# A change to a kernel

A Trainium2 kernel in Tile. Each change is traced through the code before it is run; then its result is given, and at the end why.

## The inputs

From the reference program:

~~~python
D_MODEL = 1024
BATCH = 1
SEQ = 2048
DEPTH = 1
DEC_BATCH = 8
DEC_SEQ = 4
PAST_LEN = 2048
PAGE_SIZE = 128
ATT_HEAD_DIM = 64
ATT_HEADS = (D_MODEL // 2) // ATT_HEAD_DIM
ATT_KV_HEADS = ATT_HEADS // 4
ATT_GROUP = ATT_HEADS // ATT_KV_HEADS
ATT_WIDTH = ATT_HEADS * ATT_HEAD_DIM
WINDOW = 128
NUM_BUCKETS = 32
MAX_DISTANCE = 128
HG_KEY = 128
HG_VAL = 128
HG_HEADS = (D_MODEL // 2) // HG_VAL
HG_WIDTH = HG_HEADS * HG_VAL
HG_FDIM = HG_HEADS * HG_KEY
HG_CHUNK = 64
MIX_WIDTH = ATT_WIDTH + HG_WIDTH
D_FF = ((8 * D_MODEL // 3 + 127) // 128) * 128
CONV_W = 3
RMS_EPS = 1e-6
SPLITS = (ATT_WIDTH, ATT_KV_HEADS * ATT_HEAD_DIM, ATT_KV_HEADS * ATT_HEAD_DIM,
          HG_FDIM, HG_FDIM, HG_WIDTH, HG_WIDTH)
PROJ_WIDTH = sum(SPLITS)
SPLIT_IDX = [sum(SPLITS[:i + 1]) for i in range(len(SPLITS) - 1)]
kernel_name = 'hymba_swa_sink_hgrn2_convffn_step'
_first_inputs = setup_inputs
_narrow_inputs = setup_inputs
~~~

The reference program's inputs, by name, type and shape:

~~~text
x_prompt: float32 [1, 2048, 1024]
x_sample: float32 [8, 4, 1024]
cache_k_win: float32 [1, 8, 128, 2, 64]
cache_v_win: float32 [1, 8, 128, 2, 64]
state_hgrn: float32 [1, 8, 4, 128, 128]
state_conv: float32 [1, 8, 2, 2816]
norm1_g: float32 [1, 1024]
w_in: float32 [1, 1024, 2816]
attn_sinks: float32 [1, 8]
rel_bias: float32 [32, 8]
lb_gamma: float32 [2, 512]
attn_out_g: float32 [1, 512]
hg_out_g: float32 [1, 512]
w_out: float32 [1, 1024, 1024]
norm2_g: float32 [1, 1024]
w_ffn_in: float32 [1, 1024, 5632]
conv_w: float32 [1, 3, 2816]
conv_b: float32 [1, 2816]
w_ffn_out: float32 [1, 2816, 1024]
final_g: float32 [1024]
~~~

## The kernel

This version passes the check below. Parts that the changes do not touch are left out, as marked.

~~~python
from bisect import insort
from contextlib import ExitStack, contextmanager
import numpy as np
import concourse.bass as bass
import concourse.tile as tile
from concourse import mybir
from concourse._compat import with_exitstack
F32 = mybir.dt.float32
F32R = mybir.dt.float32r
I32 = mybir.dt.int32
U8 = mybir.dt.uint8
BF16 = mybir.dt.bfloat16
AF = mybir.ActivationFunctionType
ALU = mybir.AluOpType
AX = mybir.AxisListType
P = 128
NMASK = 5 * 64 + 128
SEQ = 2048
NS = 32
KT = 8
NH = 4
DFF = 2816
NFF = DFF // P
EPS = 1e-6
NEG = -1.0e30
LEVELS = (64, 32, 16, 8, 4)
STAGES = ('vaq0123gG', 'av0q123gG', 'aqv0123gG', 'avq0123gG')
UNITS = {"v": (6, 7, 8, 9), "a": (0, 1), "q": (2, 3, 4, 5), "0": (10, 11), "1": (12, 13), "2": (14, 15), "3": (16, 17), "g": (18, 19), "G": (20, 21)}
A_ORDER = [[u for c in stages for u in UNITS[c]] for stages in STAGES]
MIX_ORDER = (4, 5, 0, 1, 2, 3, 6, 7)
XTRA = 544
QS = 2
TQ = [512, 512, 544, 512]
BLK = [[(0, 512)], [(0, 512)], [(0, 272), (272, 272)], [(0, 512)]]
TF = [512, 528]
CH = [[(0, 512)], [(0, 264), (264, 264)]]
AHEAD1 = 10
FI_ORDER = [(j, p) for j in range(AHEAD1) for p in (1, 2)]
for _j in range(NFF):
# ... lines 40 to 43 left out
NKP = NFF // 2
FO_ORDER = [(1, 5, 6, 3, 7, 2, 4), (1, 6, 7, 4, 5, 3, 2)]
V_N1, V_N2, V_NF, V_AG, V_HG, V_LB, V_CW, V_CB, V_SK, V_SR = 0, 8, 16, 24, 28, 32, 40, 106, 128, 136
V_N = 137
C_ID, C_M1 = 0, 128
C_N = 144
ENG = {mybir.EngineType.PE, mybir.EngineType.DVE, mybir.EngineType.Activation}
@with_exitstack
def hybrid_step(ctx, tc, ins, outs):
    nc = tc.nc
    LOOK, STEP, WAHEAD, FAHEAD, YAHEAD = 10, 2, 3, 6, 4
    WINDOW, GAP, AHEAD, PEN, SWITCH = 1.0, 0.2, 0.0, 8.0, 1.3
    P_EVAC, P_W, P_SIDE, P_N, P_A, P_H, P_FIN, P_START = 2.0, 1.0, 0.5, 0.8, 0.2, 0.1, 0.0, 1.5
    RESERVE = {"xx": 5}
    U_MIX = 6
    IDLE, OVER = 0.5, 0.1
    P_B = 1.0
    DGAP, SGAP = 0.5, -1.0
    NSUM, NORM, MIX = "23gG", "3gG", "G"
    clk = {"pe": 0.0, "act": 0.0, "dve": 0.0, "pool": 0.0, "sp": 0.0, "link": 0.0}
    wrote, used = {}, {}
    psum = set()
    nc.scalar.preload_act_table_set("natural_log_exp_and_others")
    table = ["e"]
    HOP = {("act", "dve"): 0.14, ("dve", "act"): 0.13, ("pe", "act"): 0.2, ("pe", "dve"): 0.2,
           ("dve", "pe"): 0.26, ("act", "pe"): 0.28}
    tiles, tracked, live, room, left = {}, {}, {}, {}, {}
    class Tile:
        def __init__(self, tag):
            self.tag, self.started, self.freed, self.closed = tag, False, False, False
            self.pend, self.writers = [], 0
    class Lane:
        def __init__(self, prio, background=False, lasting=False):
            self.q, self.tiles, self.kept = [], [], set()
            self.prio, self.background, self.lasting = prio, background, lasting
    class Op:
        def __init__(self, eng, cost, outs, srcs, fn, kind):
            self.eng, self.cost, self.outs, self.srcs, self.fn, self.kind = eng, cost, outs, srcs, fn, kind
            self.lane, self.done, self.stores = None, False, eng == "dma" and any(tiles[n].tag is not None and n not in holds for n in srcs)
    lanes = []
    ctx_lane = [None]
    class Part:
        def __init__(self, ap, part):
            self.ap, self.shape, self.dtype, self.name = ap, ap.shape, ap.dtype, f"{ap.tensor.name}#{part}"
        def bitcast(self, dt):
            p = Part(self.ap.bitcast(dt), 0)
            p.name = self.name
            return p
        def rearrange(self, *args, **kw):
            p = Part(self.ap.rearrange(*args, **kw), 0)
            p.name = self.name
            return p
    class Sub(Part):
        def __init__(self, base, ap, part):
            Part.__init__(self, ap, part)
            inside[self.name] = base.tensor.name
            holds.add(base.tensor.name)
        def __getitem__(self, key):
            s = Part.__new__(Sub)
            s.ap = self.ap[key]
            s.shape, s.dtype, s.name = s.ap.shape, s.ap.dtype, self.name
            return s
    inside, holds = {}, set()
    def plain(a):
        return a.ap if isinstance(a, Part) else a
    def names(*aps):
        return [a.name if isinstance(a, Part) else a.tensor.name for a in aps if isinstance(a, Part) or hasattr(a, "tensor")]
    def tile_of(n):
        if n not in tiles:
            tiles[n] = Tile(None)
        return tiles[n]
    def alloc(pool, shape, dt, tag, name, bufs):
        t = pool.tile(shape, dt, tag=tag, name=name, bufs=bufs)
        n = t.tensor.name
        tiles[n] = Tile(tag)
        tracked.setdefault(tag, {})[n] = tiles[n]
        live.setdefault(tag, 0)
        left.setdefault(tag, [(0.0, "pe")] * bufs)
        room[tag] = bufs
        if ctx_lane[0] is not None:
            ctx_lane[0].tiles.append(n)
        return t
    def free(n, t):
        t.freed = True
        if t.started:
            live[t.tag] -= 1
            insort(left[t.tag], max(wrote.get(n, (0.0, "pe")), used.get(n, (0.0, "pe"))))
        tracked[t.tag].pop(n, None)
    def close(*ts):
        for a in ts:
            n = a if isinstance(a, str) else a.tensor.name
            t = tiles[n]
            if t.closed:
                continue
            t.closed = True
            if not t.pend and not t.freed and t.tag is not None:
                free(n, t)
    def keep(*ts):
        ctx_lane[0].kept.update(names(*ts))
    def ready_at(op):
# ... lines 144 to 160 left out
        return t
    def note(eng, cost, outs, srcs, t):
        if eng == "dma":
            clk["sp"] += 0.48
# ... lines 165 to 191 left out
        cost = op.cost
# ... lines 193 to 218 left out
    def blocked(op):
        for n in op.srcs:
            for p in tiles[n].pend:
                if p is op or not tiles[n].writers:
                    break
                if n in p.outs:
                    return True
        for n in op.outs:
            q = tiles[n].pend
            if q and q[0] is not op:
                return True
        return False
# ... lines 231 to 274 left out
    seq = [0]
    def submit(eng, cost, outs, srcs, fn, kind=None):
        srcs = srcs + [inside[n] for n in {*outs, *srcs} if n in inside]
        for n in (*outs, *srcs):
            tile_of(n)
        op = Op(eng, cost, outs, srcs, fn, kind)
        if ctx_lane[0] is None:
            b = blockers(op)
            if b:
                work(lambda: all(p.done for p in b), {p.lane for p in b})
            work(lambda: fits(op))
            while eng == "pe" and ready_at(op) > clk["pe"] + IDLE:
                p = choose(clk["pe"], until=ready_at(op))
                if p is None:
                    break
                issue(p)
            issue(op)
            return
        seq[0] += 1
        op.seq = seq[0]
        op.lane = ctx_lane[0]
        op.lane.q.append(op)
        for n in {*outs, *srcs}:
            tiles[n].pend.append(op)
            tiles[n].writers += n in outs
# ... lines 300 to 323 left out
    def poll():
        while True:
            op = choose(clk["pe"])
            if op is None:
                return
            issue(op)
    def work(done, wanted=()):
        while not done():
            op = choose(clk["pe"], wanted)
            if op is None:
                raise RuntimeError("no lane can go on: " + str({t: (live[t], room[t]) for t in live}))
            issue(op)
    @contextmanager
    def on(lane):
        old, ctx_lane[0] = ctx_lane[0], lane
        yield
        ctx_lane[0] = old
    def lay(gen, prio=0.0, background=False):
        lane = Lane(prio, background)
        with on(lane):
            for _ in gen:
                pass
        for n in lane.tiles:
            if n not in lane.kept:
                close(n)
        if lane.q:
            lanes.append(lane)
        return lane
    def drain(*ls):
        work(lambda: not any(x.q for x in ls), ls)
    evac = Lane(P_EVAC, lasting=True)
    wlane = Lane(P_W, True, True)
    side = Lane(P_SIDE, lasting=True)
    lanes += [evac, wlane, side]
    def width_of(a):
        return int(np.prod(a.shape[1:]))
    def act(out, in_, func, claim=None, **kw):
        kind = {AF.Exp: "e", AF.Ln: "e", AF.Sigmoid: "s", AF.Silu: "u"}.get(func)
        ptrs = names(kw.get("bias"), kw.get("scale"))
        submit("act", 0.19 + 0.1 * len(ptrs) + width_of(out) / 1204,
               names(out, kw.get("accum_out"), claim),
               names(in_) + ptrs, lambda: nc.scalar.activation(plain(out), plain(in_), func, **kw), kind)
    class Vector:
        def __getattr__(self, op):
            def make(*args, **kw):
                out = kw.get("out", args[0] if args else None)
                srcs = names(*args[1:], *(v for k, v in kw.items() if k not in ("out", "accum_out")))
                rate = 957
                if op in ("tensor_copy", "tensor_scalar"):
                    src = kw.get("in0", args[1] if len(args) > 1 else None)
                    rate *= 1 if src.tensor.name in psum else 2
                ptrs = len(names(kw.get("scalar"), kw.get("scalar1"), kw.get("scalar2")))
                submit("dve", 0.15 + 0.061 * ptrs + width_of(out) / rate, names(out, kw.get("accum_out")), srcs,
                       lambda: getattr(nc.vector, op)(*map(plain, args), **{k: plain(v) for k, v in kw.items()}))
            return make
    dve = Vector()
    def fill(t, v):
        submit("pool", 0.1 + width_of(t) / 1200, names(t), [], lambda: nc.gpsimd.memset(t, v))
    def mm(out, lhsT, rhs, start, stop, more=False):
        n = width_of(out)
        m = width_of(lhsT)
        submit("pe", 0.008 + n / 2296 if lhsT.dtype == F32R else max(m, n) / 571, names(out), names(lhsT, rhs),
               lambda: nc.tensor.matmul(plain(out), lhsT=plain(lhsT), rhs=plain(rhs), start=start, stop=stop,
                                        skip_group_check=more))
    def mm_rows(outs, lhsTs, rhss, start, stop):
        def both():
            for o, a, b in zip(outs, lhsTs, rhss):
                nc.tensor.matmul(plain(o), lhsT=plain(a), rhs=plain(b), start=start, stop=stop)
        submit("pe", 0.012 + width_of(outs[0]) / 2296, names(*outs), names(*lhsTs, *rhss), both)
    def tr(out, in_, identity):
        submit("pe", 0.107, names(out), names(in_, identity), lambda: nc.tensor.transpose(out, in_, identity))
    def dma(dst, src):
        submit("dma", int(np.prod(dst.shape)) * 4 / 330e3, names(dst), names(src), lambda: nc.sync.dma_start(plain(dst), plain(src)))
    cst = ctx.enter_context(tc.tile_pool(name="cst", bufs=1))
    wp = ctx.enter_context(tc.tile_pool(name="wp", bufs=2))
    xp = ctx.enter_context(tc.tile_pool(name="xp", bufs=1))
    sp = ctx.enter_context(tc.tile_pool(name="sp", bufs=1))
    pg = ctx.enter_context(tc.tile_pool(name="pg", bufs=1, space=bass.MemoryType.PSUM))
    pm = ctx.enter_context(tc.tile_pool(name="pm", bufs=1, space=bass.MemoryType.PSUM))
    dp = ctx.enter_context(tc.tile_pool(name="dp", bufs=1, space=bass.MemoryType.DRAM))
    NX, NA, NB, NL = 53, 8, 7, 5
    NRAW, NHL = 4, 6
    def xx(shape, name, dt=F32):
        return alloc(xp, shape, dt, "xx", name, NX)
    def ta(shape, name, dt=F32):
        return alloc(xp, shape, dt, "ta", name, NA)
    def tb(shape, name, dt=F32):
        return alloc(xp, shape, dt, "tb", name, NB)
    def ld(shape, name, dt=F32):
        return alloc(xp, shape, dt, "ld", name, NL)
    def bank(pool, shape, tag, name, bufs):
        t = alloc(pool, shape, F32, tag, name, bufs)
        psum.update(names(t))
        return t
    def gbank(shape, name):
        return bank(pg, shape, "g", name, 2)
    def obank(shape, name):
        return bank(pm, shape, "o", name, 2)
    def mbank(shape, name):
        return bank(pm, shape, "m", name, 4)
    ctx.enter_context(tc.manual_schedule(engines=ENG))
    def small(shape, name, bufs=4):
        return alloc(sp, shape, F32, "s_" + name, name, bufs)
    def hilo(src, hi, lo):
        act(hi, src, AF.Copy)
        dve.tensor_tensor(out=lo, in0=src, in1=hi.bitcast(F32), op=ALU.subtract)
    order = []
    for half in range(2):
# ... lines 432 to 441 left out
    wlow = {(name, u): dp.tile([P, 1024], F32, tag=f"low_{name}{u}", name=f"low_{name}{u}")
            for name, n in (("w_in", len(A_ORDER[0])), ("w_out", KT)) for u in range(n)}
    def load_unit(i, name, u, q):
# ... lines 445 to 447 left out
        if q == 0:
            act(hi, raw, AF.Copy, claim=lo)
            dve.tensor_tensor(out=lo, in0=raw, in1=hi.bitcast(F32), op=ALU.subtract)
            dma(wlow[name, u], lo.bitcast(F32))
        else:
            dma(lo.bitcast(F32), wlow[name, u])
            act(hi, raw, AF.Copy)
        close(raw)
        return hi, lo
    def split_w(i, src, n=512):
        hl = alloc(wp, [P, 1024], F32R, "hl", f"wp{i}", NHL)
        act(hl[:, 0:n], src, AF.Copy)
        dve.tensor_tensor(out=hl[:, n:2 * n], in0=src, in1=hl[:, 0:n].bitcast(F32), op=ALU.subtract)
        return hl[:, 0:n], hl[:, n:2 * n]
    def sums_of(j):
        (_, a1, b1), _, (s2,) = wraw[j]
        dve.tensor_tensor(out=a1, in0=a1, in1=s2, op=ALU.add)
        dve.tensor_tensor(out=b1, in0=b1, in1=s2, op=ALU.subtract)
        close(s2)
    def load_fi(i, j, p):
        def raw(c):
            t = alloc(wp, [P, 1024], F32, "raw", f"wr{i}{c}", NRAW)
            parts = [Sub(t, t[:, 512 * z:512 * z + 512], z) for z in range(2)]
            for z in range(2):
                dma(parts[z], ins["w_fi"][2 * j + c][:, 512 * z:512 * z + 512])
            return t, *parts
# ... lines 474 to 510 left out
    def load_fo(i, p, k, half):
        o, n = (0, 512) if half is None else (256 * half, 256)
        raw = alloc(wp, [P, n], F32, "raw", f"wr{i}", NRAW)
        if p in (1, 2, 4):
            o += 512 * (p == 4)
            dma(raw, ins["w_fo"][k + NKP * (p != 1)][:, o:o + n])
        else:
            dma(raw, fo_sum[k][:, {5: 0, 7: 1, 3: 2, 6: 3}[p], o:o + n])
        w = split_w(i, raw, n)
        close(raw)
        return w
    fo_sum = [dp.tile([P, 4, 512], F32, tag=f"fos{k}", name=f"fos{k}") for k in range(NKP)]
# ... lines 523 to 535 left out
    def prefetch(upto):
        while wnext["load"] < min(upto, len(order)):
            i = wnext["load"]
            name, u, n = order[i]
            with on(wlane):
                if name == "fi":
                    wtiles[i] = load_fi(i, u, n)
                elif name == "fo":
                    wtiles[i] = load_fo(i, u, *n)
                else:
                    wtiles[i] = load_unit(i, name, u, n)
            wnext["load"] += 1
    def take(name, u, width):
        i = wnext["take"]
        assert order[i][:2] == (name, u), (order[i], name, u)
        ahead = WAHEAD if name[0] == "w" else FAHEAD
        prefetch(i + ahead)
        wnext["take"] += 1
        return tuple(t.rearrange("p (k f) -> p k f", f=width) for t in wtiles[i])
    def done(n=None):
        upto = wnext["take"] if n is None else wnext["done"] + n
        while wnext["done"] < upto:
            close(*names(*wtiles.pop(wnext["done"])))
            wnext["done"] += 1
    def gemm(out, terms, first=True, last=True, more=False):
        n = 3 * len(terms)
        i = 0
        for wh, wl, xh, xl in terms:
            for a, b in ((wh, xh), (wh, xl), (wl, xh)):
                mm(out, lhsT=a, rhs=b, start=(first and i == 0), stop=(last and i == n - 1), more=more)
                i += 1
                if i % STEP == 0:
                    poll()
    def tick():
        i = wnext["take"]
        prefetch(i + (WAHEAD if i < len(order) and order[i][0][0] == "w" else FAHEAD))
        poll()
    PARTS = [(0, 128), (128, 128), (256, 256)]
    xraw = []
    vec = cst.tile([P, V_N], F32, tag="vec", name="vec")
# ... lines 576 to 588 left out
    con = cst.tile([P, C_N], F32, tag="con", name="con")
    dma(con, ins["con"])
    ident = con[:, C_ID:C_ID + P]
    reset = cst.tile([P, XTRA], BF16, tag="reset", name="reset")
# ... lines 593 to 595 left out
    ones = cst.tile([P, P], F32, tag="ones", name="ones")
    fill(ones, 1.0)
    epsc = cst.tile([P, 1], F32, tag="epsc", name="epsc")
    fill(epsc, EPS)
    def rms_rstd(acc, width, dim, name, pieces):
        r = tb([P, width], f"rs_{name}")
        for o, n in pieces:
            ps = mbank([P, n], f"ss_{name}")
            mm(ps, lhsT=ones, rhs=acc[:, o:o + n], start=True, stop=True)
            act(r[:, o:o + n], ps, AF.Ln, scale=1.0 / dim, bias=epsc)
            act(r[:, o:o + n], r[:, o:o + n], AF.Exp, scale=-0.5)
        return r
    def add_square(acc, x, name):
        t = (xx if acc is None and name not in ("an", "n1 ") else tb)([P, x.shape[1]], f"sq_{name.strip()}")
        act(t, x, AF.Square)
        if acc is None:
            return t
        dve.tensor_tensor(out=acc, in0=acc, in1=t, op=ALU.add)
        close(t)
        return acc
    accs = {}
    def squares(q, key, get, n, name=None):
        acc = None
        for k in range(n):
            acc = add_square(acc, get(k), name or key)
        keep(acc)
        accs[key, q] = acc
        yield
# ... lines 624 to 639 left out
    def load_x(q, k, alloc=ld):
        t = alloc([P, TQ[q]], f"xr{q}_{k}_")
        dma(t, ins[f"x{q}"][:, k, :])
        return t
    def norm1_sum(q):
        return squares(q, "n1", lambda k: load_x(q, k), KT, name="n1 " if q == 2 else "n1")
    def norm1(q):
        xn[q] = ([], [])
        return norm_hilo(q, "n1", lambda k: load_x(q, k), KT, V_N1, 1024, xn[q], inplace=True)
# ... lines 649 to 678 left out
    lmask = cst.tile([P, NMASK], U8, tag="lmask", name="lmask")
# ... lines 680 to 690 left out
    scr = dp.tile([8, 384], F32, tag="scr", name="scr")
    bias = []
    def build_bias():
        rps = mbank([8, 384], "rps")
        mm(rps, lhsT=one_b[:, 384:392], rhs=one_b[:, :384], start=True, stop=True)
# ... lines 696 to 706 left out
        for h2 in range(4):
# ... lines 708 to 710 left out
            bt = cst.tile([P, 2, 256], F32, tag=f"bias{h2}", name=f"bias{h2}")
# ... lines 712 to 714 left out
    def bias_sample():
# ... lines 716 to 733 left out
        dve.tensor_tensor(out=bias_s[:, :, P:160].rearrange("p z (b t) -> p z b t", t=4),
                          in0=btmp.rearrange("p (z b) t -> p z b t", z=2),
                          in1=bneg.rearrange("p (z b) -> p z b", z=2).unsqueeze(3).to_broadcast([P, 2, 8, 4]), op=ALU.add)
        return bias_s
    lbt = cst.tile([P, 3, NH], F32, tag="lbt", name="lbt")
# ... lines 739 to 742 left out
    with on(side):
        dve.tensor_tensor(out=lm, in0=g0, in1=g1, op=ALU.max)
        dve.tensor_tensor(out=e0, in0=g0, in1=lm, op=ALU.subtract)
        dve.tensor_tensor(out=e1, in0=g1, in1=lm, op=ALU.subtract)
        act(e0, e0, AF.Exp)
        act(e1, e1, AF.Exp)
        dve.tensor_tensor(out=e1, in0=e0, in1=e1, op=ALU.add)
        dve.reciprocal(e1, e1)
        dve.tensor_tensor(out=lm, in0=e0, in1=e1, op=ALU.mult)
        dve.tensor_scalar(out=lbt[:, 0, :], in0=lm, scalar1=1.0e-18, scalar2=None, op0=ALU.max)
        dve.tensor_scalar(out=lbt[:, 1, :], in0=lm, scalar1=-1.0, scalar2=1.0, op0=ALU.mult, op1=ALU.add)
        dve.tensor_scalar(out=lbt[:, 2, :], in0=lm, scalar1=1.0, scalar2=None, op0=ALU.subtract)
    close(lm, e0, e1)
    ctail = cst.tile([P, NFF, 2], F32, tag="ctail", name="ctail")
    fill(ctail, 0.0)
    kprev = [None]
    vprev = [None]
# ... lines 760 to 763 left out
    def prod(q, name, u, w, src, pname):
        xh, xl = src
        for o, n in BLK[q]:
            ps = gbank([P, n], pname)
            gemm(ps, [(w[0][:, k, :], w[1][:, k, :], xh[k][:, o:o + n], xl[k][:, o:o + n]) for k in range(KT)])
            with on(evac):
                yield o, n, ps
            close(ps)
    def att_proj(q, units, st):
        T = TQ[q]
# ... lines 774 to 779 left out
        for u in units:
# ... lines 781 to 783 left out
            for o, n, ps in prod(q, "w_in", u, w, xn[q], "ga"):
                if u == 0:
                    hi, lo = kh[:, o:o + n], kl[:, o:o + n]
                    act(hi, ps, AF.Copy)
                    dve.tensor_tensor(out=lo, in0=ps, in1=hi.bitcast(F32), op=ALU.subtract)
                    if q in (QS, 3) and o + n == T:
                        dve.tensor_copy(st["kraw"], ps[:, n - st["kraw"].shape[1]:n])
                elif u == 1:
                    act(vt[:, o:o + n], ps, AF.Copy)
                else:
                    act(qo[:, u - 2, o:o + n], ps, AF.Copy, scale=0.125)
            if u == 5:
                lay(attention(q, st), P_A)
                close(kh, kl, vt, qo)
                if st["kraw"] is not None:
                    close(st["kraw"])
            done()
            tick()
    def attention(q, st):
        (kh, kl), vt, qo = st["k"], st["vt"], st["qo"]
        kj = kprev[0]
        vp = []
        def pad_v(src):
            vtp = mbank([P, P], "vtp")
            tr(vtp, src, ident)
            v = xx([P, 8, 64], "vpad", F32R)
            fill(v.bitcast(F32), 0.0)
            src = vtp.rearrange("p (a d) -> p a d", a=2)
            act(v[:, 0:4:3, :], src, AF.Copy)
            dve.tensor_tensor(out=v[:, 4:8:3, :], in0=src, in1=v[:, 0:4:3, :].bitcast(F32), op=ALU.subtract)
            return v
        if kj is not None:
            for t, s in zip(kj, (kh, kl)):
                dve.tensor_copy(t[:, P:256], s[:, 0:P].bitcast(F32))
        vlast = pad_v(vprev[0]) if q else None
        if q:
            close(vprev[0])
        qhl = {}
        def split_q(j):
            qh, ql = tb([P, 4, P], "qh", F32R), tb([P, 4, P], "ql", F32R)
            hilo(qo[:, :, j * P:(j + 1) * P], qh, ql)
            qhl[j] = (qh, ql)
        split_q(0)
        vp.append(pad_v(vt[:, 0:P]))
        yield
        def scores(j, hp):
            has = not (q == 0 and j == 0)
            nk = 256 if has else P
            if j == 0:
                kc = kj if has else (kh[:, 0:P], kl[:, 0:P])
            else:
                kc = (kh[:, (j - 1) * P:(j + 1) * P], kl[:, (j - 1) * P:(j + 1) * P])
            vb = [vlast if j == 0 else vp[j - 1], vp[j]] if has else [vp[j]]
            qh, ql = qhl[j]
            rows = [slice(64 * kv, 64 * kv + 64) for kv in range(2)]
            mx = small([P, 4], "mx", 2)
            ngm = small([P, 4], "ngm", 2)
            den = small([P, 4], "den", 2)
            es = small([P, 4], "es", 2)
            sps_ = [mbank([P, 2, nk], "sps") for _ in range(2)]
            for c2 in range(2):
                c = 2 * hp + c2
                for i, (a, b) in enumerate(((qh, kc[0]), (qh, kc[1]), (ql, kc[0]))):
                    mm_rows([t[:, c2, :] for t in sps_], [a[r, c, :] for r in rows], [b[r, :] for r in rows],
                            start=(i == 0), stop=(i == 2))
            pt = [ta([P, 2, nk], "pp") for _ in range(2)]
            for c2 in range(2):
                for kv in range(2):
                    sink = V_SK + 4 * kv + 2 * hp + c2
                    dve.tensor_tensor_reduce(out=pt[kv][:, c2, :], in0=sps_[kv][:, c2, :],
                                             in1=bias[2 * kv + hp][:, c2, 256 - nk:256], scale=1.0,
                                             scalar=vec[:, sink:sink + 1], op0=ALU.add, op1=ALU.max,
                                             accum_out=mx[:, 2 * kv + c2:2 * kv + c2 + 1])
            dve.tensor_scalar(out=ngm, in0=mx, scalar1=-1.0, scalar2=None, op0=ALU.mult)
            sinks = vec[:, V_SK:V_SK + 8].rearrange("p (v h c) -> p h v c", v=2, h=2)[:, hp]
            dve.tensor_tensor(out=es.rearrange("p (v c) -> p v c", v=2), in0=sinks,
                              in1=mx.rearrange("p (v c) -> p v c", v=2), op=ALU.subtract)
            act(es, es, AF.Exp)
            for c in range(4):
                act(pt[c // 2][:, c % 2, :], pt[c // 2][:, c % 2, :], AF.Exp, bias=ngm[:, c:c + 1],
                    accum_out=den[:, c:c + 1])
            return j, hp, pt, vb, nk, den, es
        def scale(u):
            j, hp, pt, vb, nk, den, es = u
            dve.tensor_tensor(out=den, in0=den, in1=es, op=ALU.add)
            dve.reciprocal(den, den)
            for c in range(4):
                p_ = pt[c // 2][:, c % 2, :]
                dve.tensor_scalar(out=p_, in0=p_, scalar1=den[:, c:c + 1], scalar2=None, op0=ALU.mult)
            return j, hp, pt, vb, nk
        opsd = {}
        def flip(u, kb):
            j, hp, pt, vb, nk = u
            tp = mbank([P, 4, P], "tp")
            for c in range(4):
                tr(tp[:, c, :], pt[c // 2][:, c % 2, kb * P:(kb + 1) * P], ident)
            th = tb([P, 4, P], "th", F32R)
            tl = tb([P, 4, P], "tl", F32R)
            act(th, tp, AF.Copy)
            dve.tensor_tensor(out=tl, in0=tp, in1=th.bitcast(F32), op=ALU.subtract)
            return u, kb, th, tl
        def values(f):
            (j, hp, pt, vb, nk), kb, th, tl = f
            last = nk // P - 1
            if hp == 0 and kb == 0:
                opsd[j] = obank([P, 4, P], "ops")
            ops = opsd[j][:, 2 * hp:2 * hp + 2, :].rearrange("p a d -> p (a d)")
            vf = vb[kb].rearrange("p a d -> p (a d)")
            for kv in range(2):
                vh, vl = vf[:, P * kv:P * kv + P], vf[:, 256 + P * kv:256 + P * kv + P]
                for i, (a, b) in enumerate(((vh, th), (vh, tl), (vl, th))):
                    mm(ops, lhsT=a, rhs=b[:, 2 * kv:2 * kv + 2, :].rearrange("p a d -> p (a d)"),
                       start=(kv == 0 and kb == 0 and i == 0), stop=(kv == 1 and kb == last and i == 2))
            if hp == 1 and kb == last:
                act(qo[:, :, j * P:(j + 1) * P], opsd.pop(j), AF.Copy)
        prev = None
        pend = None
        for j in range(4):
            for hp in range(2):
                if pend is not None:
                    values(pend)
                if prev is not None:
                    pend = flip(prev, 0)
                cur = scores(j, hp)
                yield
                if pend is not None:
                    values(pend)
                    pend = flip(prev, 1) if prev[4] > P else None
                prev = scale(cur)
                if hp == 1 and j < 3:
                    split_q(j + 1)
                    vp.append(pad_v(vt[:, (j + 1) * P:(j + 2) * P]))
# ... lines 916 to 918 left out
        if q < 3:
# ... lines 920 to 922 left out
            keep(*kprev[0])
            for t, s in zip(kprev[0], (kh, kl)):
                dve.tensor_copy(t[:, 0:P], s[:, 384:512].bitcast(F32))
            vprev[0] = alloc(sp, [P, P], F32, "vlast", "vlast", 1)
# ... lines 927 to 954 left out
    def attention_sample(qo, kraw, vt, bias_s):
        dma(outs["nks"], kraw)
        dma(outs["nvs"], vt[:, 512:544])
        qbd = xx([P, 8, 4, 2, 4], "qbd")
        fill(qbd, 0.0)
        for kv in range(2):
            r = slice(64 * kv, 64 * kv + 64)
            dve.tensor_copy(qbd[r, :, :, kv, :], qo[r, :, 512:544].rearrange("p c (b t) -> p b t c", t=4))
        ck, cv = [], []
        for z in range(2):
# ... lines 965 to 1008 left out
        ops = obank([P, 8, 4, 2, 4], "opss")
# ... lines 1010 to 1014 left out
        for kv in range(2):
# ... lines 1016 to 1018 left out
    def val_proj(q):
        xh, xl = xn[q]
        vh = [xx([P, 512], f"vh{q}{j}") for j in range(4)]
# ... lines 1022 to 1024 left out
        for g in range(2):
# ... lines 1026 to 1047 left out
            tick()
        vhs[q] = vh
    def bview(t, b, w=512):
        return t[:, :w].rearrange("p (n two b) -> p n two b", two=2, b=b)
    def head_proj(q, h):
        T = TQ[q]
# ... lines 1054 to 1056 left out
        for o, n, ps in prod(q, "w_in", 0, w, xn[q], "gf"):
            act(sg[:, o:o + n], ps, AF.Copy)
        done()
        tick()
        w = take("w_in", 11 + 2 * h, P)
        for o, n, ps in prod(q, "w_in", 0, w, xn[q], "gq"):
# ... lines 1063 to 1072 left out
    def gate_pair(q, h):
        T = TQ[q]
        raw = xx([P, T], "graw")
        w = take("w_in", 18 + h, P)
        for o, n, ps in prod(q, "w_in", 0, w, xn[q], "gg"):
            act(raw[:, o:o + n], ps, AF.Copy)
        done()
        tick()
        w = take("w_in", 19 + h, P)
        g = xx([P, T], "gate")
        for i, (o, n, ps) in enumerate(prod(q, "w_in", 0, w, xn[q], "gg")):
            act(g[:, o:o + n], ps, AF.Sigmoid)
            if i == 0:
                sg = tb([P, T], "gsg")
                act(sg, raw, AF.Sigmoid)
            dve.scalar_tensor_tensor(out=g[:, o:o + n], in0=ps, scalar=vec[:, V_HG + h + 1:V_HG + h + 2],
                                     in1=g[:, o:o + n], op0=ALU.mult, op1=ALU.mult)
        with on(side):
            dve.scalar_tensor_tensor(out=raw, in0=raw, scalar=vec[:, V_HG + h:V_HG + h + 1], in1=sg,
                                     op0=ALU.mult, op1=ALU.mult)
            for i, t in enumerate((raw, g)):
                m = mixt[q, 4 + h + i]
                dve.tensor_tensor(out=m, in0=m, in1=t, op=ALU.mult)
# ... lines 1096 to 1098 left out
    def hgrn(q, h, sg, qs):
        T = TQ[q]
        vh = vhs[q]
        lbc, oml, nml = lbt[:, 0, h:h + 1], lbt[:, 1, h:h + 1], lbt[:, 2, h:h + 1]
        cb = xx([P, T], "cb")
# ... lines 1104 to 1106 left out
        kk = sg
        act(kk, sg, AF.Identity, scale=nml, bias=oml)
        A = xx([P, 4, P], "amat")
        fill(A, 0.0)
        yield
        ek, eq = ta([P, T], "ek"), ta([P, T], "eq")
        f4 = [t.rearrange("p (n f) -> p n f", f=4) for t in (eq, cb)]
        dve.tensor_tensor(out=f4[0], in0=f4[1], in1=f4[1][:, :, 1:2].to_broadcast([P, T // 4, 4]), op=ALU.subtract)
        act(ek, eq, AF.Exp, scale=-1.0)
        act(eq, eq, AF.Exp)
        dve.tensor_tensor(out=ek, in0=ek, in1=kk, op=ALU.mult)
        dve.tensor_tensor(out=eq, in0=eq, in1=qs, op=ALU.mult)
        ps = mbank([P, 4, P], "lps0")
        for c in range(4):
            mm(ps[:, c, :], lhsT=ek[:, c * P:(c + 1) * P], rhs=eq[:, c * P:(c + 1) * P], start=True, stop=True)
        dve.copy_predicated(out=A, mask=lmask[:, 320:448].unsqueeze(1).to_broadcast([P, 4, P]), data=ps)
        smp = hgrn_sample(h, ek, eq, vh) if q == QS else iter(())
        next(smp, None)
        lev = {}
        def level(b):
            e = ta([P, 512], "lev")
            ev, cv_, qv, kv_ = bview(e, b), bview(cb, b), bview(qs, b), bview(kk, b)
            n = 512 // (2 * b)
            dve.tensor_tensor(out=ev, in0=cv_, in1=cv_[:, :, 0:1, b - 1:b].to_broadcast([P, n, 2, b]), op=ALU.subtract)
            act(ev[:, :, 1, :], ev[:, :, 1, :], AF.Exp)
            act(ev[:, :, 0, :], ev[:, :, 0, :], AF.Exp, scale=-1.0)
            lev[b] = e
        def level2(b):
            ev, qv, kv_ = bview(lev[b], b), bview(qs, b), bview(kk, b)
            dve.tensor_tensor(out=ev[:, :, 1, :], in0=ev[:, :, 1, :], in1=qv[:, :, 1, :], op=ALU.mult)
            dve.tensor_tensor(out=ev[:, :, 0, :], in0=ev[:, :, 0, :], in1=kv_[:, :, 0, :], op=ALU.mult)
        def pairs(b):
            r0 = P - b
            ps = mbank([r0, 4, 64], "lps")
            for c in range(4):
                l = lev[b][:, c * P:(c + 1) * P]
                mm(ps[:, c, :], lhsT=l[:, :r0], rhs=bview(l, b, P)[:, :, 1, :], start=True, stop=True)
            li = LEVELS.index(b)
            m = lmask[:r0, 64 * li:64 * li + 64].rearrange("p (n b) -> p n b", b=b)
            dve.copy_predicated(out=A[:r0].rearrange("p c (n two b) -> p c n two b", two=2, b=b)[:, :, :, 1, :],
                                mask=m.unsqueeze(1).to_broadcast([r0, 4, 64 // b, b]),
                                data=ps.rearrange("p c (n b) -> p c n b", b=b))
        for b in LEVELS:
            level(b)
            level2(b)
            pairs(b)
            yield
        cb4 = cb[:, :512].rearrange("p (c t) -> p c t", t=P)
        ke = ta([P, T], "ke")
        dve.tensor_tensor(out=ke[:, :512].rearrange("p (c t) -> p c t", t=P), in0=cb4[:, :, P - 1:P].to_broadcast([P, 4, P]),
                          in1=cb4, op=ALU.subtract)
        if q == QS:
            cs8 = cb[:, 512:544].rearrange("p (b t) -> p b t", t=4)
            dve.tensor_tensor(out=ke[:, 512:544].rearrange("p (b t) -> p b t", t=4),
                              in0=cs8[:, :, 3:4].to_broadcast([P, 8, 4]), in1=cs8, op=ALU.subtract)
        act(ke, ke, AF.Exp)
        ebl = small([P, 12], "ebl")
# ... lines 1164 to 1170 left out
        dve.tensor_tensor(out=qe, in0=qe, in1=qs, op=ALU.mult)
        ktp = mbank([P, 4, P], "ktp")
        for c in range(4):
            tr(ktp[:, c, :], ke[:, c * P:(c + 1) * P], ident)
        kt = tb([P, 4, P], "kt")
        act(kt, ktp, AF.Copy)
        yield
        ups = mbank([P, 4, P], "ups")
        hv = slice(h * P, (h + 1) * P)
        for c in range(4):
            mm(ups[:, c, :], lhsT=kt[:, c, :], rhs=vh[c][:, hv], start=True, stop=True)
        ss = [state[h]]
        sm = ta([P, 3, P], "smid")
        for c in range(4):
            S = ss[-1]
# ... lines 1186 to 1193 left out
        yield
        ops = obank([P, 4, P], "oph")
        for c in range(4):
            mm(ops[:, c, :], lhsT=vh[c][:, hv], rhs=A[:, c, :], start=True, stop=ss[c] is None)
            if ss[c] is not None:
                mm(ops[:, c, :], lhsT=ss[c], rhs=qe[:, c * P:(c + 1) * P], start=False, stop=True)
        osq = tb([P, T], "osq")
        act(osq[:, :512], ops.rearrange("p c t -> p (c t)"), AF.Square)
        pcs = [(0, 512)]
        if q == 3:
# ... lines 1204 to 1214 left out
        keep(t)
        dve.tensor_tensor(out=t[:, :512], in0=ops.rearrange("p c t -> p (c t)"), in1=r[:, :512], op=ALU.mult)
        if q == QS:
            dve.tensor_tensor(out=t[:, 512:544], in0=ops_s, in1=r[:, 512:544], op=ALU.mult)
        for _ in smp:
            yield
    def hgrn_sample(h, ek, eq, vh):
        w = slice(512, 544)
        hv = slice(h * P, (h + 1) * P)
        vs = vh[4]
        ps = mbank([NS, NS], "lpss")
        mm(ps, lhsT=ek[:, w], rhs=eq[:, w], start=True, stop=True)
        A = small([NS, NS], "amats", 2)
        fill(A, 0.0)
        dve.copy_predicated(out=A, mask=lmask[0:NS, 320:320 + NS], data=ps)
        ke, qe, ebl = yield
        tps = mbank([NS, P], "ktps")
        tr(tps, ke[:, w], ident)
        kt = ta([NS, P], "kts")
        act(kt, tps, AF.Copy)
        s0 = [ld([P, 4, P], "s0") for _ in range(2)]
        for z in range(2):
            dma(s0[z], ins["st"][:, h, 4 * z:4 * z + 4, :])
        ops_s = mbank([P, NS], "ophs")
        mm(ops_s, lhsT=vs[:, hv], rhs=A, start=True, stop=False)
        for z in range(2):
            for b in range(4):
                bb = 4 * z + b
                mm(ops_s[:, 4 * bb:4 * bb + 4], lhsT=s0[z][:, b, :],
                                 rhs=qe[:, 512 + 4 * bb:516 + 4 * bb], start=False, stop=(bb == 7))
        yield ops_s
        for z in range(2):
            vm = ta([NS, 4, P], "vm")
            dve.tensor_tensor(out=vm, in0=vs[:, hv].unsqueeze(1).to_broadcast([NS, 4, P]),
                              in1=bm[:, 4 * z:4 * z + 4].unsqueeze(2).to_broadcast([NS, 4, P]), op=ALU.mult)
            yield
            ups = mbank([P, 4, P], "upss")
            mm(ups.rearrange("p b v -> p (b v)"), lhsT=kt, rhs=vm.rearrange("p b v -> p (b v)"),
                             start=True, stop=True)
            for b in range(4):
                dve.scalar_tensor_tensor(out=s0[z][:, b, :], in0=s0[z][:, b, :], scalar=ebl[:, 4 + 4 * z + b:5 + 4 * z + b],
                                         in1=ups[:, b, :], op0=ALU.mult, op1=ALU.add)
            dma(outs["nss"][:, h, 4 * z:4 * z + 4, :], s0[z])
    bm = cst.tile([NS, 8], F32, tag="bm", name="bm")
# ... lines 1259 to 1285 left out
    def split_mix(q):
        mh, ml = mhl[q] = ([], [])
        for k in MIX_ORDER:
            t = mixt.pop((q, k))
            mh.append(xx([P, TQ[q]], f"mh{q}{k}", F32R))
            act(mh[-1], t, AF.Copy)
            ml.append(xx([P, TQ[q]], f"ml{q}{k}", F32R))
            keep(mh[-1], ml[-1])
            dve.tensor_tensor(out=ml[-1], in0=t, in1=mh[-1].bitcast(F32), op=ALU.subtract)
            close(t)
            yield
    x1d = [[[dp.tile([P, TF[h]], F32, tag=f"x1d{h}{c}{u}", name=f"x1d{h}{c}{u}") for u in range(KT)] for c in range(2)]
           for h in range(2)]
    yd = [[[dp.tile([P, TF[h]], F32, tag=f"yd{h}{c}{j}", name=f"yd{h}{c}{j}") for j in range(NFF)] for c in range(2)]
          for h in range(2)]
    xs1 = cst.tile([P, KT, 16], F32, tag="xs1", name="xs1")
    def mixer_out(q, ahead=None):
# ... lines 1303 to 1305 left out
        T, F = TQ[q], TF[half]
# ... lines 1307 to 1339 left out
    def norm2(q):
        half, c = q // 2, q % 2
        F = TF[half]
# ... lines 1343 to 1347 left out
        ops = xops.setdefault(half, {})
        def normal(k):
            dve.scalar_tensor_tensor(out=h[k], in0=h[k], scalar=vec[:, V_N2 + k:V_N2 + k + 1], in1=r,
                                     op0=ALU.mult, op1=ALU.mult)
        def split(p, k, src):
            hi, lo = ((ta if p == 6 else xx)([P, F], f"{z}_x{half}{p}{k}_", F32R) for z in ("hi", "lo"))
            keep(hi, lo)
            hilo(src, hi, lo)
            ops.setdefault(p, []).append((hi, lo))
# ... lines 1357 to 1386 left out
    early_d = [[[dp.tile([P, n], F32, tag=f"early{h}{j}{z}", name=f"early{h}{j}{z}") for z, n in enumerate((TF[h], 514 + 24 * h))]
                for j in range(AHEAD1)] for h in range(2)]
    def ffn_in(half, after=None):
        F, pieces = TF[half], CH[half]
        ops = xops.pop(half)
# ... lines 1392 to 1395 left out
        def samples(a):
            return a[:, 514:538].rearrange("p (b t) -> p b t", t=6)
# ... lines 1398 to 1415 left out
        def spill(j):
            d = st[j]
            for z, key in enumerate(("t1", ("a", 0))):
                t = d.pop(key)
                dma(early_d[half][j][z], t)
                close(t)
        def fetch(j):
            d = st[j]
            d["t1"] = xx([P, F], "ft1")
            d["a", 0] = ld([P, 514 + 24 * half], "fa")
            for z, key in enumerate(("t1", ("a", 0))):
                dma(d[key], early_d[half][j][z])
# ... lines 1428 to 1441 left out
        def put(j, c, s):
            dma(yd[half][c][j], s)
# ... lines 1444 to 1521 left out
    CHAIN = {1: 0, 6: 0, 7: 0, 4: 0, 5: 1, 3: 1, 2: 2}
    TO = {1: (0, 0), 2: (0, 0), 6: (0, 1), 3: (0, 1), 4: (1, 0), 7: (1, 1), 5: (1, 1)}
    def ffn_out(half, after=None):
# ... lines 1525 to 1531 left out
        def load(r, c, k):
            t = y[r, c, k] = xx([P, F], f"y{r}{c}{k}_")
            dma(t, yd[half][c][k + NKP * r])
            return t
        def make(p, k):
            def sub(out, a, b, op=ALU.subtract):
                dve.tensor_tensor(out=out, in0=a, in1=b, op=op)
                return out
# ... lines 1540 to 1580 left out
        def ymake(upto):
            while ynext["make"] < min(upto, len(todo)):
                with on(lane):
                    make(*todo[ynext["make"]])
                ynext["make"] += 1
        acc_ = {}
        total = {}
        def accumulators(r, c):
            if (r, c) in total:
                return
            total[r, c] = ts = [(ta if c == r else xx)([P, F], f"x1o{half}{r}{c}{m}") for m in range(4)]
            for m in range(4):
                dma(ts[m], x1d[half][c][4 * r + m])
        last = {TO[p]: p for p in seq}
        whole = {}
        def add(p, m, z, ps):
            (r, c), (o, n) = TO[p], pieces[z]
            t = total[r, c][m]
            dve.tensor_tensor(out=t[:, o:o + n], in0=t[:, o:o + n], in1=ps, op=ALU.add)
        def square(p, m):
            r, c = TO[p]
            if last[r, c] == p:
                with on(side):
                    accs["nf", c] = add_square(accs.get(("nf", c)), total[r, c][m], "nf")
                whole[c] = whole.get(c, 0) + 1
                if whole[c] == KT and (half or c == 0):
                    lay(final(half, c, total[0, c] + total[1, c]), P_FIN if half == 0 else P_N)
        nz = len(pieces)
        banks = {}
        def new_banks(p, ms):
            for m in ms:
                if alternate:
                    pool = (gbank, gbank, obank, obank)[m] if p == 1 else mbank
                    banks[CHAIN[p], m] = [pool([P, F], "fo")]
                else:
                    banks[CHAIN[p], m] = [(gbank, obank, mbank, mbank)[m]([P, n], "fo") for _, n in pieces]
# ... lines 1617 to 1654 left out
    def final(half, c, ts):
        F = TF[half]
# ... lines 1657 to 1668 left out
    for half in range(2):
# ... lines 1670 to 1673 left out
        if half == 1:
            work(lambda: not any("bias0" in n for x in lanes for op in x.q for n in op.srcs))
            cst_s[0] = cst.tile([P, NFF, 8, 2], F32, tag="bias0", name="cst_s")
# ... lines 1677 to 1682 left out
        def along(j, p):
            if half == 0 and j >= 3 and (p == 7 or p == 3 and j < 6):
                lay(sum_fo(*sums.pop(0)), P_FIN)
            if j == NFF - 1 and p in (5, 7, 4):
                if not outputs:
                    gen = ffn_out(half, ahead)
                    outputs.extend((gen, next(gen)))
                outputs[1]((5, 7, 4).index(p) + 1)
        def ahead(p):
            if half == 0 and p == 7:
                lay(norm1_sum(2), P_N)
            if half == 0 and p == 4:
                lay(norm1(2), P_N)
# ... lines 1696 to 1700 left out
def _buckets(n):
    n = np.maximum(n, 0)
    nf = np.maximum(n, 1).astype(np.float32)
    large = 16 + (np.log(nf / np.float32(16)) / np.float32(np.log(8.0)) * np.float32(16)).astype(np.int32)
    return np.where(n < 16, n, np.minimum(large, 31))
# ... lines 1706 to 1731 left out
    return con, lm, onehot.astype(np.float32), msk, sel, bm, np.ascontiguousarray(np.eye(P, dtype=np.float32)[::-1])
def _tile_k(w):
    k = w.shape[0] // P
    return w.reshape(k, P, w.shape[1]).transpose(1, 0, 2).reshape(P, -1)
def _layout(i):
# ... lines 1737 to 1745 left out
    qh, fh, ih, gh = (w[:, 768 + 512 * j:1280 + 512 * j] for j in range(4))
# ... lines 1747 to 1756 left out
    rows = [np.concatenate([wo[64 * c:64 * c + 64], wo[256 + 64 * c:320 + 64 * c]], 0) for c in range(4)]
# ... lines 1758 to 1770 left out
    def col(v):
        return v.reshape(-1, P).T
    cw = i["conv_w"][0]
    lb = i["lb_gamma"]
    a["vec"] = np.ascontiguousarray(np.concatenate(
        [col(i["norm1_g"][0]), col(i["norm2_g"][0]), col(i["final_g"]), agp, col(i["hg_out_g"][0]),
         col(lb[0]), col(lb[1]), col(cw[0]), col(cw[1]), col(cw[2]), col(i["conv_b"][0]),
         np.broadcast_to(sink[None, :], (P, 8)), np.tile(sink, 16)[:, None]], 1))
# ... lines 1779 to 1787 left out
OUTS = {
# ... lines 1789 to 1793 left out
def _unlayout(o):
    y = [o[f"y{q}"][:, :, :512] for q in range(4)] + [o[f"y{q}"][:, :, 512:] for q in (2, 3)]
    y = np.concatenate(y, 2).transpose(2, 1, 0).reshape(SEQ + NS, 1024)
    def kv(t):
        return t.T.reshape(1, 1, P, 2, 64)
    def kvs(c, n):
        return np.concatenate([c, n.T.reshape(8, 4, P)], 1).reshape(1, 8, P, 2, 64)
# ... lines 1801 to 1808 left out
def kernel(**inputs):
# ... lines 1810 to 1813 left out
    ins = {n: nc.dram_tensor("in_" + n, a.shape, mybir.dt.from_np(a.dtype), kind="ExternalInput").ap()
           for n, a in arrays.items()}
    outs = {n: nc.dram_tensor("out_" + n, s, F32, kind="ExternalOutput").ap() for n, s in OUTS.items()}
# ... lines 1817 to 1823 left out
~~~

## The check

Each version is built for the chip and then run in the instruction-level simulator with its race detector on. The run must end, and the outputs must be finite and agree with the reference within bounds. A version can fail by a data race, a semaphore race, a deadlock, NaN or inf, wrong values, a read of memory that it has not written, or a refusal by the build. The simulator fills memory that was never written with NaN and refuses most reads of bytes that still belong to an earlier tile. Tile gives a tile its slot at its first write; tiles of one tag take their slots in the order in which the code first writes them, while other ready work may be reordered; a deadlock over slots is found when the kernel is built.

## Change 1, to the kernel above

~~~diff
--- before.py
+++ after.py
@@ -24,7 +24,7 @@
 EPS = 1e-6
 NEG = -1.0e30
 LEVELS = (64, 32, 16, 8, 4)
-STAGES = ('vaq0123gG', 'av0q123gG', 'aqv0123gG', 'avq0123gG')
+STAGES = ('vaq0123gG', 'aqv0123gG', 'aqv0123gG', 'avq0123gG')
 UNITS = {"v": (6, 7, 8, 9), "a": (0, 1), "q": (2, 3, 4, 5), "0": (10, 11), "1": (12, 13), "2": (14, 15), "3": (16, 17), "g": (18, 19), "G": (20, 21)}
 A_ORDER = [[u for c in stages for u in UNITS[c]] for stages in STAGES]
 MIX_ORDER = (4, 5, 0, 1, 2, 3, 6, 7)
@@ -385,11 +385,12 @@
         submit("pe", 0.008 + n / 2296 if lhsT.dtype == F32R else max(m, n) / 571, names(out), names(lhsT, rhs),
                lambda: nc.tensor.matmul(plain(out), lhsT=plain(lhsT), rhs=plain(rhs), start=start, stop=stop,
                                         skip_group_check=more))
-    def mm_rows(outs, lhsTs, rhss, start, stop):
-        def both():
-            for o, a, b in zip(outs, lhsTs, rhss):
+    def mm_tiles(cost, products):
+        def issue_all():
+            for o, a, b, start, stop in products:
                 nc.tensor.matmul(plain(o), lhsT=plain(a), rhs=plain(b), start=start, stop=stop)
-        submit("pe", 0.012 + width_of(outs[0]) / 2296, names(*outs), names(*lhsTs, *rhss), both)
+        outs, srcs = ([n for p in products for n in names(*p[i])] for i in (slice(0, 1), slice(1, 3)))
+        submit("pe", cost, list(dict.fromkeys(outs)), list(dict.fromkeys(srcs)), issue_all)
     def tr(out, in_, identity):
         submit("pe", 0.107, names(out), names(in_, identity), lambda: nc.tensor.transpose(out, in_, identity))
     def dma(dst, src):
@@ -806,11 +807,8 @@
         def pad_v(src):
             vtp = mbank([P, P], "vtp")
             tr(vtp, src, ident)
-            v = xx([P, 8, 64], "vpad", F32R)
-            fill(v.bitcast(F32), 0.0)
-            src = vtp.rearrange("p (a d) -> p a d", a=2)
-            act(v[:, 0:4:3, :], src, AF.Copy)
-            dve.tensor_tensor(out=v[:, 4:8:3, :], in0=src, in1=v[:, 0:4:3, :].bitcast(F32), op=ALU.subtract)
+            v = tb([P, P], "vkey")
+            act(v, vtp, AF.Copy)
             return v
         if kj is not None:
             for t, s in zip(kj, (kh, kl)):
@@ -841,11 +839,9 @@
             den = small([P, 4], "den", 2)
             es = small([P, 4], "es", 2)
             sps_ = [mbank([P, 2, nk], "sps") for _ in range(2)]
-            for c2 in range(2):
-                c = 2 * hp + c2
-                for i, (a, b) in enumerate(((qh, kc[0]), (qh, kc[1]), (ql, kc[0]))):
-                    mm_rows([t[:, c2, :] for t in sps_], [a[r, c, :] for r in rows], [b[r, :] for r in rows],
-                            start=(i == 0), stop=(i == 2))
+            mm_tiles(0.2 + 6 * (0.012 + nk / 2296), [
+                (sps_[kv][:, c2, :], a[rows[kv], 2 * hp + c2, :], b[rows[kv], :], i == 0, i == 2)
+                for c2 in range(2) for i, (a, b) in enumerate(((qh, kc[0]), (qh, kc[1]), (ql, kc[0]))) for kv in range(2)])
             pt = [ta([P, 2, nk], "pp") for _ in range(2)]
             for c2 in range(2):
                 for kv in range(2):
@@ -877,23 +873,16 @@
             tp = mbank([P, 4, P], "tp")
             for c in range(4):
                 tr(tp[:, c, :], pt[c // 2][:, c % 2, kb * P:(kb + 1) * P], ident)
-            th = tb([P, 4, P], "th", F32R)
-            tl = tb([P, 4, P], "tl", F32R)
+            th = tb([P, 4, P], "th")
             act(th, tp, AF.Copy)
-            dve.tensor_tensor(out=tl, in0=tp, in1=th.bitcast(F32), op=ALU.subtract)
-            return u, kb, th, tl
+            return u, kb, th
         def values(f):
-            (j, hp, pt, vb, nk), kb, th, tl = f
+            (j, hp, pt, vb, nk), kb, th = f
             last = nk // P - 1
             if hp == 0 and kb == 0:
                 opsd[j] = obank([P, 4, P], "ops")
-            ops = opsd[j][:, 2 * hp:2 * hp + 2, :].rearrange("p a d -> p (a d)")
-            vf = vb[kb].rearrange("p a d -> p (a d)")
-            for kv in range(2):
-                vh, vl = vf[:, P * kv:P * kv + P], vf[:, 256 + P * kv:256 + P * kv + P]
-                for i, (a, b) in enumerate(((vh, th), (vh, tl), (vl, th))):
-                    mm(ops, lhsT=a, rhs=b[:, 2 * kv:2 * kv + 2, :].rearrange("p a d -> p (a d)"),
-                       start=(kv == 0 and kb == 0 and i == 0), stop=(kv == 1 and kb == last and i == 2))
+            mm_tiles(0.48, [(opsd[j][64 * kv:64 * kv + 64, 2 * hp:2 * hp + 2, :], vb[kb][:, 64 * kv:64 * kv + 64],
+                             th[:, 2 * kv:2 * kv + 2, :], kb == 0, kb == last) for kv in range(2)])
             if hp == 1 and kb == last:
                 act(qo[:, :, j * P:(j + 1) * P], opsd.pop(j), AF.Copy)
         prev = None
@@ -1117,8 +1106,8 @@
         dve.tensor_tensor(out=ek, in0=ek, in1=kk, op=ALU.mult)
         dve.tensor_tensor(out=eq, in0=eq, in1=qs, op=ALU.mult)
         ps = mbank([P, 4, P], "lps0")
-        for c in range(4):
-            mm(ps[:, c, :], lhsT=ek[:, c * P:(c + 1) * P], rhs=eq[:, c * P:(c + 1) * P], start=True, stop=True)
+        mm_tiles(0.45, [(ps[r:r + 32, c, r:r + 32], ek[:, c * P + r:c * P + r + 32], eq[:, c * P + r:c * P + r + 32], True, True)
+                        for c in range(4) for r in range(0, P, 32)])
         dve.copy_predicated(out=A, mask=lmask[:, 320:448].unsqueeze(1).to_broadcast([P, 4, P]), data=ps)
         smp = hgrn_sample(h, ek, eq, vh) if q == QS else iter(())
         next(smp, None)
@@ -1138,9 +1127,18 @@
         def pairs(b):
             r0 = P - b
             ps = mbank([r0, 4, 64], "lps")
-            for c in range(4):
-                l = lev[b][:, c * P:(c + 1) * P]
-                mm(ps[:, c, :], lhsT=l[:, :r0], rhs=bview(l, b, P)[:, :, 1, :], start=True, stop=True)
+            if b == 64:
+                for c in range(4):
+                    l = lev[b][:, c * P:(c + 1) * P]
+                    mm(ps[:, c, :], lhsT=l[:, :r0], rhs=bview(l, b, P)[:, :, 1, :], start=True, stop=True)
+            else:
+                m = max(1, 16 // b)
+                w = m * b
+                mm_tiles(0.45 if b < 32 else 0.32, [
+                    (ps[2 * i * w:min(2 * i * w + 32, r0), c, i * w:(i + 1) * w].rearrange("p (n b) -> p n b", b=b),
+                     lev[b][:, c * P + 2 * i * w:c * P + min(2 * i * w + 32, r0)],
+                     bview(lev[b][:, c * P:(c + 1) * P], b, P)[:, i * m:(i + 1) * m, 1, :], True, True)
+                    for c in range(4) for i in range(64 // w)])
             li = LEVELS.index(b)
             m = lmask[:r0, 64 * li:64 * li + 64].rearrange("p (n b) -> p n b", b=b)
             dve.copy_predicated(out=A[:r0].rearrange("p c (n two b) -> p c n two b", two=2, b=b)[:, :, :, 1, :],
~~~

### Trace

1. Hunks in order.
- `STAGES[1]` becomes 'aqv0123gG': `A_ORDER[1]` changes, and with it the weight order and the life of `xx` tiles in quarter 1.
- `mm_rows` becomes `mm_tiles`: one submitted op issues a list of matmuls, each with its own start and stop.
- `pad_v`: `v` is now a [128,128] F32 tile of tag "tb" (7 slots), not a padded F32R tile of tag "xx" (53 slots). The `fill` and the lo half go.
- `scores`: twelve matmuls into the two `sps_` banks (tag "m") in one op.
- `flip` and `values`: `tl` goes and `th` is F32. There are two matmuls per call into partition halves of `opsd[j]` (tag "o").
- `hgrn`: "lps0" is written as sixteen 32×32 diagonal blocks.
- `pairs`: for b<64, "lps" is written in blocks of at most 32 partitions.

2. `STAGES`. The new string equals the one quarter 2 uses and holds the same nine letters, so all 22 units appear once. Its consumers (`mixer`, lines 432 to 441) are left out. With "0" after "q", nothing printed reads a unit early.

3. `mm_tiles`. `names(*p[0:1])` gives the outputs and `names(*p[1:3])` the sources, both deduplicated, so the lane bookkeeping sees the same tiles. `issue_all` unpacks five values per product, and every call site supplies five.

4. `scores`. The comprehension runs c2, then i, then kv, the order `mm_rows` produced. Can two row tiles meet in one bank? `rows[0]` (0:64) writes `sps_[0]` and `rows[1]` (64:128) writes `sps_[1]`, two live tiles in two banks. In each bank the c2=0 group ends at i=2 before c2=1 starts, so the second start clears bits only of a finished group.

5. `pad_v` slots. Do 7 "tb" slots suffice? `lay` closes a lane's tiles only after the generator has run. At that point every op is still queued, so a tile is freed after its last op.
- `vp[j]` is last read by `values` of (j+1, hp=1, kb=0), issued in trip (j+2, hp=0).
- At the end of trip (j, 1), the old `qh`, `ql` are finished after `scores(j,1)`. The new `qh`, `ql`, `vp[j-1]`, `vp[j]`, `vp[j+1]` and the pending `th` are possibly live: 6 tiles.
- `vp[j-1]` is still needed, since `prev` is (j,1) with `vb=[vp[j-1], vp[j]]`.
- In trip (j+1, 0), `values(pend)` frees one `th` before `flip` takes another, so the count stays 6.
- The old peak was `qh`, `ql`, `th`, `tl`: 4. One slot remains for other lanes.
- `fits`, `safe` and `choose` are left out, so a slot stall at build is possible but not shown.

6. `values`. Shapes: lhsT `vb[kb][:, 64kv:64kv+64]` is [128 keys, 64]; rhs `th[:, 2kv:2kv+2, :]` is [128, 2, 128]; out is [64, 2, 128] at partition 0 or 64. Both are legal column positions, and both operands are F32.
- The old padding put kv=0 values in columns 0:64 (slot 0) and kv=1 values in columns 64:128 (slot 3), so the output partitions are unchanged.
- Does kv=1's start spoil kv=0's group? The Trainium skill, "PSUM — Partial Sum Buffer", states that a first matmul clears bits over the bank only in the quadrants it writes. kv=0 covers quadrants 0–1 and kv=1 covers 2–3, so they are independent.
- Call order for one j: (hp0,kb0), (hp0,kb1), (hp1,kb0), (hp1,kb1). The hp1 start follows the hp0 stop and leaves the data.
- For q=0, j=0: `last=0`, so start and stop fall together.
- All 128×512 elements are written before `act(qo..., opsd.pop(j))`.

7. "lps0". `ps = mbank([P, 4, P], "lps0")` is a fresh 2 KiB bank. The products write, for each c, `ps[0:32,c,0:32]`, `ps[32:64,c,32:64]`, `ps[64:96,c,64:96]` and `ps[96:128,c,96:128]`.
- That is 4×32×32 = 4096 of 16384 elements per c. Positions 0/32/64/96 match the output partitions, and all share row tile 0.
- The next line is unchanged: `dve.copy_predicated(out=A, mask=lmask[:, 320:448]..., data=ps)`. Its `data` access pattern is the whole tile.
- Who writes `ps[0, 0, 32:128]` under this name before that read? No matmul does, and no memset of `ps` exists; `fill(A, 0.0)` touches only `A`.
- The old four matmuls each wrote `ps[:, c, :]` in full, and that cover is gone.
- The mask, built in `_constants` (left out), governs which elements reach `A`, not which bytes the operand names.
- Tag "m" has 4 banks. Before the first `hgrn`, the "ss_" tiles and the attention tiles ("vtp", "sps", "tp") take them. The off-diagonal bytes therefore belong to an earlier tile, and the simulator refuses such a read.
- If a bank region were untouched, the read is of memory never written, which is the same class.

8. `pairs`, run by hand.
- b=64 is the old path, fully written.
- b=32: r0=96, m=1, w=32. i=0 writes partitions 0:32, columns 0:32; i=1 writes 64:96, columns 32:64. Partitions 32:64 are never written.
- b=16: r0=112, w=16, i=0..3. Partitions are 0:32, 32:64, 64:96 and 96:112, with columns 16i:16i+16.
- b=8: m=2, w=16, r0=120, and the last block is 96:120. b=4: m=4, r0=124, and the last block is 96:124.
- Each rhs has w columns and matches its output.
- The reader takes `data=ps.rearrange(...)` over [r0, 4, 64], so it has the same gap as step 7, later in program order.

9. Removed work. The Pool `fill` of "vpad" and the DVE subtractions for the lo halves go. `v` and `th` are each fully written by one `act` before the matmuls read them, and Tile orders those pairs. SBUF does not grow: "vkey" needs 512 B per partition, under the existing "tb" size.

10. Weighing.
- The slot pressure of step 5 would appear at build, but it fits at 6 of 7 on the printed lines and is only possible.
- The partial write of "lps0" followed by a whole-tile read is certain on every schedule, at the first `hgrn` of quarter 0, ahead of the `pairs` gaps.
- If the masked elements were not counted as read, the values could be right; the printed operand names them all.
- Forecast: the run stops at the `copy_predicated` on "lps0" with a read of PSUM bytes that tile has not written.

Verdict before the run: it reads memory that it has not written, or goes out of bounds (chance of passing: 12 in 100).

### Result

The version read memory that it had not written, or went out of bounds.

~~~text
RuntimeError: Attempt to read data for psum tensor lps0_1241 (id: 64) accessed memory that's potentially conflicting with
  - bps_398 (line 116, id: 7)
  - sps_992 (line 116, id: 25)
  - vtp_1008 (line 116, 
~~~

## Trying a fix

Step 7 found it: `lps0_1241` is the "lps0" bank, and `bps_398`, `sps_992` and `vtp_1008` are earlier owners of its unwritten bytes; the message is cut after them. The reader must name only written blocks. Step 8's "lps" readers need the same, so both are narrowed.

~~~diff
--- before.py
+++ after.py
@@ -1109,5 +1109,8 @@
         mm_tiles(0.45, [(ps[r:r + 32, c, r:r + 32], ek[:, c * P + r:c * P + r + 32], eq[:, c * P + r:c * P + r + 32], True, True)
                         for c in range(4) for r in range(0, P, 32)])
-        dve.copy_predicated(out=A, mask=lmask[:, 320:448].unsqueeze(1).to_broadcast([P, 4, P]), data=ps)
+        for r in range(0, P, 32):
+            dve.copy_predicated(out=A[r:r + 32, :, r:r + 32],
+                                mask=lmask[r:r + 32, 320 + r:352 + r].unsqueeze(1).to_broadcast([32, 4, 32]),
+                                data=ps[r:r + 32, :, r:r + 32])
         smp = hgrn_sample(h, ek, eq, vh) if q == QS else iter(())
         next(smp, None)
@@ -1141,8 +1144,12 @@
                     for c in range(4) for i in range(64 // w)])
             li = LEVELS.index(b)
-            m = lmask[:r0, 64 * li:64 * li + 64].rearrange("p (n b) -> p n b", b=b)
-            dve.copy_predicated(out=A[:r0].rearrange("p c (n two b) -> p c n two b", two=2, b=b)[:, :, :, 1, :],
-                                mask=m.unsqueeze(1).to_broadcast([r0, 4, 64 // b, b]),
-                                data=ps.rearrange("p c (n b) -> p c n b", b=b))
+            w = max(b, 16)
+            for i in range(64 // w):
+                s, e = 2 * i * w, min(2 * i * w + max(32, w), r0)
+                m = lmask[s:e, 64 * li + i * w:64 * li + (i + 1) * w].rearrange("p (n b) -> p n b", b=b)
+                blk = A[s:e, :, 2 * i * w:2 * (i + 1) * w].rearrange("p c (n two b) -> p c n two b", two=2, b=b)
+                dve.copy_predicated(out=blk[:, :, :, 1, :],
+                                    mask=m.unsqueeze(1).to_broadcast([e - s, 4, w // b, b]),
+                                    data=ps[s:e, :, i * w:(i + 1) * w].rearrange("p c (n b) -> p c n b", b=b))
         for b in LEVELS:
             level(b)
~~~

Every narrowed read names exactly the rows and columns that one product per `c` writes, from partition 0, 32, 64 or 96; b=64 stays whole. Masked positions outside these blocks should be clear, so `A` keeps its zeros there. No tile is added. The risks are the extra DVE operations shifting the lane order, the "tb" pressure of step 5, and a fault in the new PE tiles that this one hid. The pass is likely. Chance of passing: 80 in 100.

The patched version was refused by the build.

~~~text
RuntimeError: no lane can go on: {'xx': (44, 53), 'raw': (0, 4), 'hl': (6, 6), 'tb': (3, 7), 'm': (4, 4), 'g': (2, 2), 'qo': (1, 1), 's_mx': (1, 2), 's_ngm': (0, 2), 's_den': (0, 2), 's_es': (0, 2), 'ta': (8, 8), 'o': (1, 2), 'kj': (0, 2), 'vlast': (0, 1), 's_ebl': (1, 4), 'S': (0, 5), 'ld': (0, 5)}
  line 566, in gemm: mm(out, lhsT=a, rhs=b, start=(first and i == 0), stop=(last and i == n - 1), more=more)
  line 385, in mm: submit("pe", 0.008 + n / 2296 if lhsT.dtype == F32R else max(m, n) / 571, names(out), names(lhsT, rhs),
  line 285, in submit: work(lambda: fits(op))
  line 334, in work: raise RuntimeError("no lane can go on: " + str({t: (live[t], room[t]) for t in live}))
~~~

### A second try, on top of the first

The run did not get far enough to test the first patch's reads: the build refuses its shape. A dry schedule is reported: "m" 4 of 4, "ta" 8 of 8 and "g" 2 of 2, with "tb" only 3 of 7, so step 5's pressure is not it. `gemm` waits for a bank in `fits`, and no lane can free one. The first patch turned each diagonal `copy_predicated` into 2 or 4 submitted operations, adding 3+1+3+3+3 = 13 per `hgrn`. Each has its own 0.15 charge and lane place. `choose` is left out; likely that shift let banks and "ta" tiles be taken in a circular wait. The first message named placed memory, so that version's lane schedule likely completed. The repair must keep its operations and costs: one submit issues all block copies.

~~~diff
--- before.py
+++ after.py
@@ -392,4 +392,9 @@
         outs, srcs = ([n for p in products for n in names(*p[i])] for i in (slice(0, 1), slice(1, 3)))
         submit("pe", cost, list(dict.fromkeys(outs)), list(dict.fromkeys(srcs)), issue_all)
+    def copy_blocks(n, blocks):
+        def issue_all():
+            for out, mask, data in blocks:
+                nc.vector.copy_predicated(out=out, mask=mask, data=data)
+        submit("dve", 0.15 + n / 957, names(blocks[0][0]), names(*blocks[0][1:]), issue_all)
     def tr(out, in_, identity):
         submit("pe", 0.107, names(out), names(in_, identity), lambda: nc.tensor.transpose(out, in_, identity))
@@ -1109,8 +1114,7 @@
         mm_tiles(0.45, [(ps[r:r + 32, c, r:r + 32], ek[:, c * P + r:c * P + r + 32], eq[:, c * P + r:c * P + r + 32], True, True)
                         for c in range(4) for r in range(0, P, 32)])
-        for r in range(0, P, 32):
-            dve.copy_predicated(out=A[r:r + 32, :, r:r + 32],
-                                mask=lmask[r:r + 32, 320 + r:352 + r].unsqueeze(1).to_broadcast([32, 4, 32]),
-                                data=ps[r:r + 32, :, r:r + 32])
+        copy_blocks(4 * P, [(A[r:r + 32, :, r:r + 32],
+                             lmask[r:r + 32, 320 + r:352 + r].unsqueeze(1).to_broadcast([32, 4, 32]),
+                             ps[r:r + 32, :, r:r + 32]) for r in range(0, P, 32)])
         smp = hgrn_sample(h, ek, eq, vh) if q == QS else iter(())
         next(smp, None)
@@ -1145,11 +1149,12 @@
             li = LEVELS.index(b)
             w = max(b, 16)
+            blocks = []
             for i in range(64 // w):
                 s, e = 2 * i * w, min(2 * i * w + max(32, w), r0)
                 m = lmask[s:e, 64 * li + i * w:64 * li + (i + 1) * w].rearrange("p (n b) -> p n b", b=b)
                 blk = A[s:e, :, 2 * i * w:2 * (i + 1) * w].rearrange("p c (n two b) -> p c n two b", two=2, b=b)
-                dve.copy_predicated(out=blk[:, :, :, 1, :],
-                                    mask=m.unsqueeze(1).to_broadcast([e - s, 4, w // b, b]),
-                                    data=ps[s:e, :, i * w:(i + 1) * w].rearrange("p c (n b) -> p c n b", b=b))
+                blocks.append((blk[:, :, :, 1, :], m.unsqueeze(1).to_broadcast([e - s, 4, w // b, b]),
+                               ps[s:e, :, i * w:(i + 1) * w].rearrange("p c (n b) -> p c n b", b=b)))
+            copy_blocks(256, blocks)
         for b in LEVELS:
             level(b)
~~~

Each site again submits one DVE operation with the same tiles and modelled cost as the unpatched change, so the lane schedule should repeat the one that reached the first message. Inside it the block copies still name only written bytes, and no slot is added. The main risk is that the unpatched change had not finished its lane schedule; another is a fault in the new PE tiles or in the partial access patterns, not yet run. Chance of passing: 82 in 100.

The patched version passed the check.

The run confirms that reads narrowed to written blocks, issued under one `submit` per site, pass; it was not run on a chip. The patch cures the fault. It gives up lane choice between block copies and counts one 0.15 for several instructions. Narrowing the reads is one repair; products that cover `ps` would be another. Try 2's circular wait guessed at the left-out `choose`; the "lps" hunk was not tested alone.

## Why change 1 failed

Before the change, four `mm(ps[:, c, :], ...)` covered the tile.

The second refusal has its own rule: `work` raises when `choose` finds no operation while its condition is unmet. Dividing a submitted operation is therefore a change to the lane schedule, even where the data flow stays the same.

The lines that build the mask are left out.

The trace in hindsight. The forecast was right, and step 7 decided it. Step 5's doubt was a stall over "tb" slots. A stall did come after the first try, but with "tb" at 3 of 7 and "m", "ta" and "g" full. The patched version keeps `vkey` in "tb" and the new `STAGES`, and passes, so the doubts of steps 2 and 5 close. Step 8's gap was never reached alone; the patch narrows those reads too. Step 10's "the values could be right" gains support: the patched version copies no off-block element and its outputs agree within bounds. The left-out mask itself stays unseen.

To carry over. When a full-tile matmul into PSUM is replaced by smaller blocks, compare the union of the output slices with the access pattern of each later reader. Treat a masked `copy_predicated` as reading its whole `data` operand in this check; the mask is no proof that a byte goes unread. Where a kernel schedules its own operations, count what a repair submits as well as what it reads.
